# A change to a kernel

A Trainium2 kernel in raw Bass. Each change is traced through the code before it is run; then its result is given, and at the end why.

## The inputs

From the reference program:

~~~python
D_MODEL = 1024
BATCH = 1
SEQ = 1024
DEPTH = 1
HEAD_DIM = 64
ATTN_HEADS = 8
ATTN_W = ATTN_HEADS * HEAD_DIM
CONV_W = 256
MEM_HEADS = 4
MEM_W = MEM_HEADS * HEAD_DIM
MIX_W = ATTN_W + CONV_W + MEM_W
N_MEM = 256
DILATED_PATTERNS = ((128, 1), (512, 4), (2048, 16))
ROPE_THETA = 500000.0
ROT_DIM = HEAD_DIM // 4
CONV_K = 31
FFN_CONV_K = 3
D_FF = 2816
IN_COLS = 3 * ATTN_W + 2 * CONV_W + MEM_W
SPLITS = (ATTN_W, 2 * ATTN_W, 3 * ATTN_W, 3 * ATTN_W + 2 * CONV_W)
NORM_EPS = 1e-6
NEG_INF = -1e30
GRID_W = 64
CTX_LEN = 256
ROPE_THETA_2 = 10000.0
F32 = jnp.float32
A_HEADS = 4
A_QK = HEAD_DIM
A_V = 2 * HEAD_DIM
A_QBLOCK = 128
B_HEADS = 4
B_DK = HEAD_DIM // 2
B_DV = HEAD_DIM
B_GATE_RANK = 16
B_GATE_TAU = 16.0
B_CHUNK = 64
C_HEADS = 4
C_DH = HEAD_DIM
NA_ROWS = 8
NA_COLS = 16
A_WIDTH = A_HEADS * A_V
B_WIDTH = B_HEADS * B_DV
C_WIDTH = C_HEADS * C_DH
MIX_WIDTH = A_WIDTH + B_WIDTH + C_WIDTH
IN_WIDTH = sum(IN_SIZES)
N_GROUPS = 4
EXPERTS_PER_GROUP = 8
TOP_K = 2
def setup_inputs(seed=0):
    out = dict(first_inputs(seed))
    for name, value in second_inputs(seed + 1).items():
        if name != "x":
            out[name + "_2"] = value
    return out
def setup_inputs(seed=0):
    import zlib
    import numpy as np
    out = dict(_drawn_inputs(seed))
    spreads = {}
    factors = {'mix_norm_g': 5.757,
     'mem_norm_g': 8.0,
     'q_norm_g': 8.0,
     'k_norm_g': 8.0,
     'mq_norm_g': 8.0,
     'mk_norm_g': 8.0,
     'conv_dw_b': 4.134,
     'conv_ln_g': 5.199,
     'conv_ln_b': 6.263,
     'ffn_norm_g': 3.53,
     'ffn_dw_b': 3.458,
     'b_mod_2': 2.802,
     'norm1_g_2': 8.0,
     'norm2_g_2': 5.651,
     'diff_lambda_2': 4.728,
     'diff_sub_g_2': 43.133,
     'gla_w_decay_2': 3.892,
     'gla_b_decay_2': 8.0,
     'gla_norm_g_2': 8.0,
     'na_rel_bias_2': 64.0,
     'b_router_group_2': 8.0,
     'b_router_expert_2': 27.761,
     'final_g_2': 8.823}
    for name, (base, spread) in spreads.items():
        noise = np.random.default_rng([zlib.crc32(name.encode()), seed]).standard_normal(out[name].shape)
        drawn = base * np.exp(spread * noise) if base else spread * noise
        out[name] = jnp.asarray(drawn.astype(out[name].dtype))
    for name, factor in factors.items():
        out[name] = (out[name] * factor).astype(out[name].dtype)
    return out
~~~

## The kernel

This version passes the check below. Parts that the changes do not touch are left out, as marked.

~~~python
from contextlib import ExitStack
import numpy as np
import concourse.bass as bass
from concourse import mybir
F32 = mybir.dt.float32
I32 = mybir.dt.int32
U32 = mybir.dt.uint32
U8 = mybir.dt.uint8
ACT = mybir.ActivationFunctionType
ALU = mybir.AluOpType
AX = mybir.AxisListType
P = 128
T = 1024
D = 1024
KD = D // P
NMEM = 256
NCTX = 256
FF = 2816
KF = FF // P
BANK = 512
EPS = 1e-6
NEG = -1e30
SCALE = 64.0 ** -0.5
class Phase:
# ... lines 25 to 32 left out
    def sb(self, name, shape, dt=F32):
        return self.ctx.enter_context(self.nc.sbuf_tensor(f"{self.tag}_{name}", shape, dt))
    def ps(self, name, shape, dt=F32):
        return self.ctx.enter_context(self.nc.psum_tensor(f"{self.tag}_{name}", shape, dt))
    def sem(self, name):
        self.sems.append(self.nc.alloc_semaphore(f"{self.tag}_{name}"))
        return self.sems[-1]
class Steps:
    def __init__(self, eng, sem):
        self.eng, self.sem, self.n, self.i, self.k = eng, sem, 0, None, 0
# ... lines 43 to 47 left out
    def done(self, ins):
        ins.then_inc(self.sem, 1)
        if self.i is None:
            self.n += 1
            self.eng.wait_ge(self.sem, self.n)
        else:
            self.k += 1
            self.eng.wait_ge(self.sem, self.i * self.per + (self.n + self.k))
# ... lines 56 to 59 left out
def cols(ap):
    return [ap[:, k, :] for k in range(ap.shape[1])]
# ... lines 62 to 79 left out
        for dst, src, sem in self.copies:
            sp.dma_start(dst, src).then_inc(sem, 16)
def head_norm(nc, tag, cst, x, gain, blk=64, eps_rows=None, gate=None, ahead=None):
# ... lines 83 to 176 left out
def attention(nc, tag, cst, pairs, q, keys, v, KT, bias=None, diff=None, window=None, scratch=None, ahead=None, scale_q=False,
# ... lines 178 to 180 left out
    I = pairs * tiles
# ... lines 182 to 197 left out
    with Phase(nc, tag) as ph:
# ... lines 199 to 227 left out
        def slot(t, x):
            if window is None:
                return x
            return window[t][x] - first_tile(t // 4) if x < seen - 2 else x + 1
        with nc.Block() as block:
# ... lines 233 to 325 left out
            def _(act):
# ... lines 327 to 334 left out
                def keep(i, g):
# ... lines 336 to 341 left out
                    for a, b in zip(cuts, cuts[1:]):
                        ins = nc.scalar.activation(
# ... lines 344 to 358 left out
            def _(dve):
                st = Steps(dve, step)
                V = nc.vector
                def top(i, u):
# ... lines 363 to 369 left out
                    if bias is not None:
                        b = bias[1](dve, bias_ready, m, u, t)
                        ins = V.tensor_tensor_reduce(p, s, b, 1.0, 3.0e38, ALU.add, ALU.min, low)
                    else:
                        ins = V.tensor_scalar(p, s, 1.0 if diff is None else -SCALE, 3.0e38, ALU.mult, ALU.min, accum_out=low)
# ... lines 375 to 406 left out
def near_biases(near, tab, made, near_in):
    classes = [(0, 8, 0), (1, 6, 0), (2, 4, 1), (6, 2, 2), (7, 0, 2)]
    first = [c[0] for c in classes]
    def of(t):
        return max(x for x in range(5) if first[x] <= t)
# ... lines 412 to 429 left out
def front(nc, din, cst, pack, vec, vecs, n, proj, conv, km, v, vm, spare):
# ... lines 431 to 438 left out
    half = 15
    with Phase(nc, tag) as ph:
# ... lines 441 to 457 left out
        S = ph.ps("S", [P, T])
# ... lines 459 to 470 left out
        x_squared, sum_added, scaled, tile_done, dve_kept, act_kept, S_ready, S_free, M_ready, M_free = (ph.sem(s) for s in (
# ... lines 472 to 481 left out
        def wait_kept(eng, j):
            if kept_by_act[j]:
                eng.wait_ge(act_kept, sum(kept_by_act[:j + 1]))
            else:
                eng.wait_ge(dve_kept, j + 1 - sum(kept_by_act[:j + 1]))
# ... lines 487 to 491 left out
        with nc.Block() as block:
# ... lines 493 to 536 left out
            def _(pe):
                def begin(j):
                    if j < 16:
                        pe.wait_ge(w_ready[j % R], 16 * (j // R + 1))
                    if j >= 2:
                        wait_kept(pe, j - 2)
# ... lines 543 to 671 left out
            def _(act):
# ... lines 673 to 681 left out
                def root(b):
# ... lines 683 to 686 left out
                    else:
# ... lines 688 to 690 left out
                        for a in (0, BANK):
                            g = a // 16
                            ins = nc.scalar.activation(roots[g:g + r, {"q": 0, "k": 1, "m": 0}[b], a:a + BANK],
                                                       M[g:g + r, a:a + BANK], ACT.Sqrt, bias=cst["eps"][g:g + r], scale=1.0 / 64)
                        ins.then_inc(rooted, 1)
                    act.wait_ge(rooted, {"q": 1, "k": 2, "m": 3, "km": 4}[b])
                    act.sem_inc(M_free, 1)
# ... lines 698 to 714 left out
                act.sem_inc(M_free, 1)
                act.wait_ge(S_ready, S_no["rstd"] + 1)
                nc.scalar.activation(rstd[:], S[:], ACT.Copy).then_inc(rstd_ready, 1)
                act.wait_ge(rstd_ready, 1)
                act.sem_inc(S_free, 1)
# ... lines 720 to 736 left out
                act.sem_inc(M_free, 1)
# ... lines 738 to 740 left out
                for c in range(2):
                    act.wait_ge(centred, c + 1)
                    nc.scalar.activation(lnsq[:, c, :], conv[:, c, :], ACT.Square).then_inc(ln_squared, 1)
                act.wait_ge(S_ready, S_no["mrstd"] + 1)
                nc.scalar.activation(mrstd[:], S[:, 0:NMEM], ACT.Copy).then_inc(mrstd_ready, 1)
                act.wait_ge(mrstd_ready, 1)
                act.sem_inc(S_free, 1)
# ... lines 748 to 751 left out
                act.sem_inc(S_free, 1)
# ... lines 753 to 769 left out
            def _(dve):
                st = Steps(dve, step)
                V = nc.vector
                def keep(j):
                    kind, c = tiles[j]
                    dve.wait_ge(tile_done, j + 1)
                    if kind == "p":
                        V.tensor_tensor(proj[:, c, :], acc[:, j % 2, :], rstd[:], ALU.mult).then_inc(dve_kept, 1)
                    else:
                        V.tensor_tensor(km[:, c, :], acc[:, j % 2, 0:NMEM], mrstd[:], ALU.mult).then_inc(dve_kept, 1)
# ... lines 780 to 784 left out
                def convolve(c, x0, x1):
# ... lines 786 to 792 left out
                    if x1 == 30:
                        dve.sem_inc(conved, 1)
# ... lines 795 to 814 left out
                def invert(b):
# ... lines 816 to 819 left out
                    for a in (0, BANK):
                        g = a // 16
                        r = roots[g:g + (4 if b == "m" else 8), {"q": 0, "k": 1, "m": 0}[b], a:a + BANK]
                        ins = V.reciprocal(r, r)
                    ins.then_inc(inverted, 1)
                def norm(b, i):
# ... lines 826 to 829 left out
                    ins = V.scalar_tensor_tensor(out=x, in0=src, scalar=gain, in1=x, op0=ALU.mult, op1=ALU.mult)
                    ins.then_inc(normed, 1)
                    dve.wait_ge(normed, H_no[b, i] + 1)
                    if b != "km" or i == 1:
                        dve.sem_inc(S_free, 1)
# ... lines 835 to 840 left out
                for k in range(KD):
                    dve.wait_ge(x_in[k], 16)
                    dve.wait_ge(x_squared, k + 1)
                    V.tensor_scalar(n[:, k, :], n[:, k, :], vecs["mix_g"][:, k:k + 1], None, ALU.mult).then_inc(scaled, 1)
                    if k == 0:
                        dve.sem_inc(sum_added, 1)
# ... lines 847 to 852 left out
                for g in (0, 32):
                    ins = V.tensor_copy(heads[g:g + 8], cst["ident"][g:g + 8, g:g + 8].unsqueeze(2).broadcast_to([8, 8, 64]))
                ins.then_inc(heads_ready, 1)
# ... lines 856 to 898 left out
                dve.sem_inc(S_free, 1)
# ... lines 900 to 924 left out
                norm("m", 0)
                norm("m", 1)
                invert("km")
# ... lines 928 to 934 stand in the diff
    items = [("po", j) for j in range(n_po)] + [("f", 0, 0), ("tok",), ("f", 0, 1), ("rstd",)]
    pos = {x: p for p, x in enumerate(items)}
    by_act = [x[0] in ("tok", "rstd") for x in items]
    with Phase(nc, tag) as ph:
        low = V[:, KF * P:KF * P + 4 * T].rearrange("p (k t) -> p k t", k=4)
# ... lines 940 to 942 left out
        sq = up[:, 1, 0:2 * T].rearrange("p (a t) -> p a t", a=2)
        ssum = rstd = ph.sb("ssum", [P, T])
        tok = ph.sb("tok", [P, TT])
# ... lines 946 to 951 stand in the diff
        ring = ph.ps("ring", [P, 4, T])
        banks = ring[:].rearrange("p r (a n) -> p (r a) n", a=2)
        B = [[x[:, :, y * BANK:(y + 1) * BANK] for y in range(2)] for x in (low, high[:])]
        tsum = [h[:, 2 * a:2 * a + 2, :].rearrange("p a (b n) -> p (a b) n", b=2) for a in range(4)]
        p1, u2 = (low[:, k, BANK:2 * BANK] for k in range(2))
        end = KF * P + 4 * T
        wsum = [[V[:, a * BANK:(a + 1) * BANK] for a in range(4)],
                [low[:, 2, BANK:2 * BANK], V[:, 4 * BANK:5 * BANK], low[:, 3, BANK:2 * BANK], V[:, end:end + BANK]]]
        wsum = [[x.rearrange("p (k n) -> p k n", k=4) for x in row] for row in wsum]
        up_ready = [ph.sem("up_ready0"), ph.sem("up_ready1")]
# ... lines 962 to 967 stand in the diff
            if by_act[p]:
                eng.wait_ge(act_kept, sum(by_act[:p + 1]))
            else:
                eng.wait_ge(dve_kept, p + 1 - sum(by_act[:p + 1]))
# ... lines 972 to 978 stand in the diff
            w = up[:, i % 2, 0:W].rearrange("p (k s n) -> p k s n", k=KD, s=2)
            return w[:, 4 * half:4 * half + 4, s, :]
        def wait_product_kept(eng, i, j):
# ... lines 982 to 985 left out
        with nc.Block() as block:
            @block.sync
            def _(sp):
                def load_up(i):
                    if i == 1:
                        sp.wait_ge(sum_added, KD)
                    if i >= 2:
                        sp.wait_ge(hid_done, i - 1)
# ... lines 994 to 1000 stand in the diff
                    sp.dma_start(h_dram[:, k, :], h[:, k, :]).then_inc(h_stored, 16)
                for i in range(1, n_up):
                    load_up(i)
                sp.wait_ge(done, product_done(n_up - 1, 2))
                sp.dma_start(w_down, din["w_down"][0]).then_inc(down_ready, 16)
                sp.wait_ge(done, product_done(n_up - 1, 6))
                sp.dma_start(h[:], h_dram).then_inc(h_back, 16)
# ... lines 1008 to 1023 stand in the diff
                    for t in range(TT):
                        mm = nc.tensor.matmul(slot(("tok",))[:, t:t + 1], ssum[:, t * P:(t + 1) * P], cst["ones"][:, 0:1],
                                              start=True, stop=True)
                    mm.then_inc(tok_ready, 1)
                def spread():
                    begin(("rstd",))
                    pe.wait_ge(tok_inverted, 1)
                    for a in (0, BANK):
                        mm = nc.tensor.matmul(slot(("rstd",))[:, a:a + BANK], cst["ones"],
# ... lines 1033 to 1035 left out
                for s in range(2):
                    x = ("f", 0, s)
                    begin(x)
                    for a in (0, BANK):
                        if a:
                            (token_sums, spread)[s]()
                        for k in range(KD):
                            if (s, a) == (0, 0):
                                pe.wait_ge(scaled, k + 1)
                            mm = nc.tensor.matmul(slot(x)[:, a:a + BANK], up[:, 0, (2 * k + s) * P:(2 * k + s + 1) * P],
                                                  n[k][:, a:a + BANK], start=(k == 0), stop=(k == KD - 1))
                    mm.then_inc(done, 1)
                for i in range(1, n_up):
                    pe.wait_ge(up_ready[i % 2], 16 * (i // 2 + 1))
                    s1, s2, s3, s4 = wsum[i % 2]
                    products = [(quarter(i, 0, 0), B[0][0]), (quarter(i, 0, 1), B[1][0]), (s2, tsum[1]), (s3, tsum[2]),
                                (s1, tsum[0]), (s4, B[1][1]), (quarter(i, 1, 1), tsum[3])]
                    for j, (wj, bj) in enumerate(products):
# ... lines 1054 to 1060 left out
                            if i == 1:
                                pe.wait_ge(tsum_ready, 1)
                        for k in range(4):
                            mm = nc.tensor.matmul(bank(i, j), wj[:, k, :], bj[:, k, :], start=(k == 0), stop=(k == 3))
# ... lines 1065 to 1071 stand in the diff
                    nc.scalar.activation(ssum[:] if k == 0 else sq[:, k % 2, :], h[:, k, :], ACT.Square).then_inc(squared, 1)
                act.wait_ge(tok_ready, 1)
                nc.scalar.activation(tok[:], slot(("tok",))[:, 0:TT], ACT.Sqrt, bias=cst["eps"], scale=1.0 / D).then_inc(act_kept, 1)
                act.wait_ge(rstd_ready, 1)
                nc.scalar.activation(rstd[:], slot(("rstd",)), ACT.Copy).then_inc(act_kept, 1)
                for i in range(n_up):
                    taps = up[:, i % 2, W:W + 8]
                    if i:
# ... lines 1080 to 1082 left out
                        nc.scalar.activation(p1, bank(i, 0), ACT.Copy).then_inc(p1_kept, 1)
                    for s in range(2):
                        if i:
                            act.wait_ge(raw_ready, 2 * (i - 1) + s + 1)
                        else:
                            wait_kept(act, pos["f", i, s])
# ... lines 1089 to 1096 left out
            def _(dve):
                st = Steps(dve, step)
                V_ = nc.vector
                def add_square(k):
                    dve.wait_ge(squared, k + 1)
                    if k == 0:
                        dve.sem_inc(sum_added, 1)
# ... lines 1104 to 1117 stand in the diff
                V_.tensor_tensor(diag, cst["ident"].unsqueeze(1).broadcast_to([P, TT, P]),
                                 tok[:].unsqueeze(2).broadcast_to([P, TT, P]), ALU.mult).then_inc(tok_inverted, 1)
                dve.wait_ge(h_stored, 16 * KD)
                st.done(V_.tensor_tensor(tsum[0], B[0][1], B[0][0], ALU.subtract))
                st.done(V_.tensor_tensor(tsum[1], B[1][1], tsum[0], ALU.subtract))
                V_.tensor_tensor(tsum[2], B[1][1], B[0][1], ALU.subtract)
                V_.tensor_tensor(tsum[3], tsum[1], B[1][0], ALU.subtract).then_inc(tsum_ready, 1)
                dve.wait_ge(tsum_ready, 1)
                dve.wait_ge(act_kept, 2)
                def weight_sums(i):
                    s1, s2, s3, s4 = wsum[i % 2]
# ... lines 1129 to 1131 left out
                    st.done(V_.tensor_tensor(s1, quarter(i, 1, 0), quarter(i, 1, 1), ALU.add))
                    st.done(V_.tensor_tensor(s2, s1, quarter(i, 0, 0), ALU.subtract))
                    V_.tensor_tensor(s3, quarter(i, 0, 0), quarter(i, 1, 0), ALU.subtract)
                    V_.tensor_tensor(s4, quarter(i, 0, 1), s2, ALU.subtract).then_inc(wsum_ready, 1)
                def assemble(i):
# ... lines 1137 to 1141 left out
                    def kept(ins, j):
                        ins.then_inc(product_kept, 1)
                        dve.wait_ge(product_kept, 6 * (i - 1) + j)
                    dve.wait_ge(p1_kept, i)
                    kept(add(raw[:, 0, first], 1, p1), 1)
                    kept(add(u2, 2, p1), 2)
                    kept(add(p1, 3, u2), 3)
                    st.done(add(u2, 4, u2))
                    kept(add(raw[:, 1, last], 4, p1), 4)
                    if i + 1 < n_up:
                        weight_sums(i + 1)
                    kept(add(raw[:, 0, last], 5, u2), 5)
                    V_.tensor_tensor(raw[:, 0, :], raw[:, 0, :], rstd[:], ALU.mult).then_inc(raw_ready, 1)
                    kept(add(raw[:, 1, first], 6, p1, ALU.subtract), 6)
                    V_.tensor_tensor(raw[:, 1, :], raw[:, 1, :], rstd[:], ALU.mult).then_inc(raw_ready, 1)
                for i in range(n_up):
                    taps = up[:, i % 2, W:W + 8]
                    if i:
# ... lines 1160 to 1166 stand in the diff
                        dve.wait_ge(middle, 2 * i + s + 1)
                        st.done(V_.scalar_tensor_tensor(out=y[:, s, 1:T], in0=raw[:, s, 0:T - 1],
                                                        scalar=taps[:, 4 * s:4 * s + 1], in1=y[:, s, 1:T], op0=ALU.mult,
# ... lines 1170 to 1173 left out
                        if s == 0:
                            dve.sem_inc(conved, 1)
                    dve.wait_ge(silu_done, i + 1)
                    V_.tensor_tensor(hidden[:, i, :], y[:, 0, :], y[:, 1, :], ALU.mult).then_inc(hid_done, 1)
def down_and_in(nc, din, vecs, cst, h, hidden, V, w_down, down_ready, mod, gains, pr, pc, v2, vr, h_dram, h_back):
# ... lines 1179 to 1185 left out
    pos = {x: p for p, x in enumerate(tiles)}
    first_q, first_r = n_fd, n_fd + len(order)
    with Phase(nc, tag) as ph:
# ... lines 1189 to 1207 left out
        d_ready = [down_ready, ph.sem("d_ready1")]
        ph.sems.append(down_ready)
# ... lines 1210 to 1213 left out
        done, dve_kept, act_kept, c_done, multiplied, summed, gains_ready, squared, sum_added, step = (ph.sem(s) for s in (
            "done", "dve_kept", "act_kept", "c_done", "multiplied", "summed", "gains_ready", "squared", "sum_added", "step"))
        tok_ready, tok_root, tok_inverted, spread, scaled, normed = (ph.sem(s) for s in (
# ... lines 1217 to 1220 left out
        def wait_kept(eng, p):
            if p < n_fd:
                eng.wait_ge(dve_kept, p + 1 if p < n_fd - 1 else n_fd + 1)
            else:
                eng.wait_ge(act_kept, p - n_fd + 1)
        with nc.Block() as block:
            @block.sync
            def _(sp):
# ... lines 1229 to 1231 left out
                def load_down(j):
                    sp.dma_start(wd[j % 2], din["w_down"][j]).then_inc(d_ready[j % 2], 16)
# ... lines 1234 to 1236 left out
                def swap(y):
                    c = turned[y]
                    wait_kept(sp, pos["q", c])
# ... lines 1240 to 1247 left out
                for j in range(n_fd):
# ... lines 1249 to 1257 left out
                    if j < n_fd - 1:
                        sp.wait_ge(dve_kept, j + 1)
                        sp.dma_start(h_dram[:, j, :], h[:, j, :]).then_inc(h_stored, 16)
                    else:
                        for x in range(2):
                            sp.wait_ge(dve_kept, j + 1 + x)
                            sp.dma_start(h_dram[:, j, x * BANK:(x + 1) * BANK], h[:, j, x * BANK:(x + 1) * BANK]).then_inc(
# ... lines 1265 to 1288 left out
            def _(pe):
                def begin(x):
                    if pos[x] >= 2:
                        wait_kept(pe, pos[x] - 2)
                    return acc[:, pos[x] % 2, :]
# ... lines 1294 to 1325 left out
                def half(y, x, at_k=None, then=None):
# ... lines 1327 to 1340 left out
                half(0, 1).then_inc(done, 1)
                half(1, 1).then_inc(done, 1)
# ... lines 1343 to 1372 left out
            def _(act):
# ... lines 1374 to 1381 left out
                def square(k):
                    act.wait_ge(dve_kept, k + 1)
# ... lines 1384 to 1390 left out
                def shift(x):
                    for k in range(KD):
                        act.wait_ge(scaled, KD * x + k + 1)
                        hx = h[:, k, x * BANK:(x + 1) * BANK]
                        nc.scalar.activation(hx, hx, ACT.Identity, bias=mod[:, k, 0:1]).then_inc(normed, 1)
                def keep(c):
                    act.wait_ge(done, pos["q", c] + 1)
                    ins = nc.scalar.activation(pr[:, c, :], acc[:, pos["q", c] % 2, 0:T], ACT.Silu if c >= 15 else ACT.Copy)
                    if c < 8:
                        ins = nc.scalar.activation(pc[:, c, :], acc[:, pos["q", c] % 2, T:T + NCTX], ACT.Copy)
                    ins.then_inc(act_kept, 1)
# ... lines 1402 to 1408 left out
                for x in range(2):
                    act.wait_ge(dve_kept, n_fd + x)
# ... lines 1411 to 1434 left out
                for c, t in rows:
                    p = pos["r", c, t]
                    act.wait_ge(done, p + 1)
                    if c == 0:
                        ins = nc.scalar.activation(v2[:, t, 0:BANK], acc[:, p % 2, 0:BANK], ACT.Copy)
                    else:
                        nc.scalar.activation(v2[:, t, BANK:768], acc[:, p % 2, 0:256], ACT.Copy)
                        ins = nc.scalar.activation(vr[:, t, :], acc[:, p % 2, 256:BANK], ACT.Copy)
                    ins.then_inc(act_kept, 1)
            @block.vector
            def _(dve):
# ... lines 1446 to 1456 left out
                def add_square(k):
                    dve.wait_ge(squared, k + 1)
                    if k == 0:
                        dve.sem_inc(sum_added, 1)
                    else:
                        V_.tensor_tensor(ssum[:], ssum[:], sq[:, k % 2, :], ALU.add).then_inc(sum_added, 1)
                        dve.wait_ge(sum_added, k + 1)
                def normalize(x):
# ... lines 1465 to 1470 left out
                    for k in range(KD):
# ... lines 1472 to 1476 left out
                        V_.scalar_tensor_tensor(out=hx, in0=hx, scalar=a1[:, k:k + 1], in1=X[:, x, :], op0=ALU.mult,
                                                op1=ALU.mult).then_inc(scaled, 1)
# ... lines 1479 to 1553 left out
BR = 96
# ... lines 1555 to 1564 left out
def gla_and_out(nc, tag, cst, vecs, din, h, h_dram, gate2, others, w, dec_in, wb, xb, pr, pc, rows, V):
# ... lines 1566 to 1574 left out
    with Phase(nc, tag) as ph:
# ... lines 1576 to 1583 left out
        S = ph.sb("S", [P, 2, C, 4 * 64])
# ... lines 1585 to 1602 left out
        scaled, args, powers, weighed, keys_ready, turned, kT_ready, decays, qe_ready = (ph.sem(s) for s in (
# ... lines 1604 to 1618 left out
        with nc.Block() as block:
# ... lines 1620 to 1748 left out
            def _(act):
# ... lines 1750 to 1762 left out
                for d in range(2):
                    end = sums[:, d, 0:T].rearrange(chunk, t=P)[:, :, (P - 1 if d == 0 else 0)]
                    ins = nc.scalar.activation(decay[:, d, :], end, ACT.Exp, scale=1.0 / 16)
# ... lines 1766 to 1770 left out
                def keep(n):
                    m = GLA_HALVES[n - 1]
                    for u in range(4):
# ... lines 1774 to 1776 left out
                        for r in range(0, P, m):
                            to = r ^ m
                            ins = nc.scalar.activation(at_unit(u // 2, u % 2)[r:r + m, :, to:to + m],
# ... lines 1780 to 1809 left out
            def _(dve):
# ... lines 1811 to 1826 left out
                def arguments(n):
                    m = GLA_HALVES[n - 1]
                    nb = T // (2 * m)
                    half = "p (n h m) -> p n h m"
                    F, B = f.rearrange(half, h=2, m=m), b.rearrange(half, h=2, m=m)
# ... lines 1832 to 1842 left out
                def keep(n):
# ... lines 1844 to 1847 left out
                    for u in range(4):
# ... lines 1849 to 1851 left out
                        if n == 0:
                            ins = V_.scalar_tensor_tensor(out=dst, in0=src, scalar=2.0, in1=mask, op0=ALU.mult, op1=ALU.mult)
                        else:
                            kept_until(dve, 4 * n + u - 4)
                            ins = V_.copy_predicated(dst, mask, src)
                        ins.then_inc(kept_dve, 1)
                def state(j):
# ... lines 1859 to 1862 left out
                    if i == 0:
                        ins = V_.tensor_copy(S[:, d, c, :], u)
                    else:
                        before = c - 1 if d == 0 else c + 1
                        dve.wait_ge(u_used, j - 1)
                        ins = V_.scalar_tensor_tensor(out=S[:, d, c, :], in0=S[:, d, before, :],
# ... lines 1869 to 1938 left out
def route(nc, tag, cst, vecs, din, h, mixed, wb, big, V, mod, a2, r, h2_dram, wu, u_ready, xb, x_ready):
# ... lines 1940 to 1943 left out
    with Phase(nc, tag) as ph:
# ... lines 1945 to 1956 left out
        lg, pen, le, cand, both, cumx = (carve(TT, x) for x in (36, E_, E_, E_, E_, E_))
# ... lines 1958 to 1969 left out
        S = ph.ps("S", [P, 2, BANK])
# ... lines 1971 to 1977 left out
        done, half_done, added, squared, sum_added, logits_ready, logits_kept, logits_turned, summed, rooted, rstd_ready = (ph.sem(s) for s in (
            "done", "half_done", "added", "squared", "sum_added", "logits_ready", "logits_kept", "logits_turned", "summed", "rooted", "rstd_ready"))
# ... lines 1980 to 1982 left out
        with nc.Block() as block:
# ... lines 1984 to 2058 left out
                nc.tensor.matmul(pre_ps, cst["before"], both.rearrange("p t e -> p (t e)"), start=True, stop=False)
# ... lines 2060 to 2066 left out
            def _(act):
                for j in range(n - 1):
# ... lines 2069 to 2072 left out
                    if j == 2:
                        act.wait_ge(row_made, 1)
                        nc.scalar.activation(r["gate5"][0:BR], S[0:BR, :, 0:4 * BR], ACT.Copy)
                        for g in range(GR):
                            ins = nc.scalar.activation(r["gate5"][BR:P, :, g * P:(g + 1) * P], S[BR:P, :, 4 * BR:BANK], ACT.Copy)
# ... lines 2078 to 2109 left out
            def _(dve):
# ... lines 2111 to 2114 left out
                def add_square(k):
                    dve.wait_ge(squared, k + 1)
                    if k == 0:
                        dve.sem_inc(sum_added, 1)
                    else:
                        V_.tensor_tensor(ssum, ssum, sq[:, k % 2, :], ALU.add).then_inc(sum_added, 1)
                        dve.wait_ge(sum_added, k + 1)
# ... lines 2122 to 2216 left out
                V_.tensor_copy(r["slot"], slotf)
                dve.wait_ge(ids_ready, 1)
                V_.tensor_copy(r["ids"][:, 0:NB], ids_ps).then_inc(ids_kept, 1)
def experts(nc, tag, cst, din, r, ids, h2_dram, y_dram, y_filled, wu, u_ready, xb, x_ready, y, hid, a2, shift):
# ... lines 2221 to 2223 left out
    with Phase(nc, tag) as ph:
# ... lines 2225 to 2243 left out
        with nc.Block() as block:
# ... lines 2245 to 2350 left out
            def _(act):
                nb = used(act)
                for s, n in ((stored[0], 16 * PARTS), (stored[1], 16 * PARTS), (xT_ready, 1), (silu_done, 1)):
                    act.sem_inc(s, n)
                def keep_x(i, u):
                    act.wait_ge(turned, i * 2 + (u + 2))
                    act.wait_ge(up_done, i * 2 + (u + 1))
                    for k in range(KD):
                        ins = nc.scalar.activation(xT[:, u, k, :], x_ps[:, k, 0:BR], ACT.Identity, bias=shift[:, k:k + 1],
                                                   scale=a2[:, k:k + 1])
                    ins.then_inc(xT_ready, 1)
# ... lines 2362 to 2391 left out
                act.sem_inc(y_kept, 1)
            @block.vector
            def _(dve):
                nb = used(dve)
                dve.sem_inc(hid_ready, 1)
                dve.sem_inc(hT_ready, 1)
                dve.sem_inc(y_kept, 1)
# ... lines 2399 to 2426 left out
                dve.sem_inc(hid_ready, 1)
def combine(nc, tag, cst, r, y_dram, h, out):
    NF, NX, NS = 3, 3, 4
    with Phase(nc, tag) as ph:
# ... lines 2431 to 2438 left out
        summed, mixed, squared, rooted, inverted, finished, gates_ready, step = (ph.sem(s) for s in (
            "summed", "mixed", "squared", "rooted", "inverted", "finished", "gates_ready", "step"))
        low, pg = ph.sb("low", [P, TT]), ph.sb("pg", [P, TT])
        with nc.Block() as block:
            @block.gpsimd
            def _(pool):
                for t in range(TT):
                    if t >= NF:
                        pool.wait_ge(mixed, t - NF + 1)
# ... lines 2448 to 2452 left out
            def _(pe):
                def residual(t):
                    if t >= NS:
                        pe.wait_ge(mixed, t - NS + 1)
# ... lines 2457 to 2472 left out
            def _(dve):
                def mix(t):
# ... lines 2475 to 2477 left out
                    nc.vector.scalar_tensor_tensor(out=x[:, t % NX, :], in0=f[:, t % NF, 1, :],
                                                   scalar=r["gate"][:, 1, t:t + 1],
                                                   in1=x_ps[:, t % NS].rearrange("p a n -> p (a n)"), op0=ALU.mult,
                                                   op1=ALU.add).then_inc(mixed, 1)
# ... lines 2482 to 2502 left out
            def _(act):
                for t in range(TT):
                    act.wait_ge(mixed, t + 1)
# ... lines 2506 to 2516 left out
def second_block(nc, din, cst, vecs, h, mod, neg_lam, sub_g, pr, pc, v2, vr, o2_first):
    with ExitStack() as ctx:
            def sb(name, shape, dt=F32):
                return ctx.enter_context(nc.sbuf_tensor(name, shape, dt))
# ... lines 2521 to 2534 left out
def experts_block(nc, din, cst, vecs, h, h_dram, mod, a2, big, pc, vr, V, w_o2, dec_in, y_dram, y_filled, out, stack):
    with ExitStack() as outer:
        def keep(name, shape, dt=F32):
            return outer.enter_context(nc.sbuf_tensor(name, shape, dt))
        h2_dram = nc.dram_tensor("h2_dram", (T, D), F32).ap()
        slot, gates = keep("slot", [P, 2, TT], I32), keep("gates", [P, 2, TT])
# ... lines 2541 to 2549 left out
        with nc.sbuf_tensor("wb", [P, KD, 2 * P], F32) as wb:
# ... lines 2551 to 2563 left out
    before = np.triu(np.ones((P, P)), 1).astype(f)
# ... lines 2565 to 2594 left out
def program(nc, din, out, upto=99):
    small, tables = constants()
    with ExitStack() as ctx:
        def sb(name, shape, dt=F32):
            return ctx.enter_context(nc.sbuf_tensor(name, shape, dt))
        width = sum(a.shape[1] for a in small.values())
        pack = sb("pack", [P, width])
        cst, o = {}, 0
# ... lines 2603 to 2606 left out
        vecs, o = {}, 0
# ... lines 2608 to 2612 left out
        h_dram = nc.dram_tensor("h_dram", (P, KD, T), F32).ap()
        y_filled, x_back, h_back, down_ready = (nc.alloc_semaphore(x) for x in ("y_filled", "x_back", "h_back", "down_ready"))
# ... lines 2615 to 2617 left out
        with ExitStack() as stack:
            def inner(name, shape, dt=F32):
                return stack.enter_context(nc.sbuf_tensor(name, shape, dt))
            big = inner("big", [P, KF, T])
            proj, conv = big[:, 0:14, :], big[:, 14:16, :]
# ... lines 2623 to 2625 left out
            front(nc, din, cst, pack, vec, vecs, h, proj, conv, km, v, vm, big[:, 21, :])
            if upto == 1:
                return
            with nc.sbuf_tensor("dil", [P, 1920], F32) as dil, nc.semaphore("dil_in") as dil_in:
# ... lines 2630 to 2639 left out
                attention(nc, "a1", cst, 4, proj[:, 4:8, :], [(proj[:, 8:12, :], T)], v, T // P, bias=(None, dilated),
                          second=h[:].rearrange("p k t -> p (k t)"))
            V = inner("V", [P, (TT + 2) * 768])
            with ExitStack() as short:
                w_po = Weights(nc, lambda name, shape: short.enter_context(nc.sbuf_tensor(name, shape, F32)), "po",
# ... lines 2645 to 2652 stand in the diff
            flat = big[:].rearrange("p a n -> p (a n)")
            pr = big[:, 0:17, :]
            pc = flat[:, 17 * T:19 * T].rearrange("p (a n) -> p a n", a=8)
            vr = flat[:, 19 * T:19 * T + (TT + 2) * 256].rearrange("p (t n) -> p t n", n=256)
            v2 = V[:].rearrange("p (t n) -> p t n", n=768)
            down_and_in(nc, din, vecs, cst, h, big, V, V[:, 0:KF * P], down_ready, mod, (a1[:], ac[:], a2[:], shc[:]), pr, pc, v2,
                        vr, h_dram, h_back)
# ... lines 2660 to 2666 left out
            second_block(nc, din, cst, vecs, h, mod, neg_lam, sub_g[:], pr, pc, v2, vr, o2_first)
            experts_block(nc, din, cst, vecs, h, h_dram, mod, a2[:], big, pc, vr, V, (w_o2, w_o2_ready), dec_in, y_dram, y_filled, out, stack)
VECS = [("mix_g", KD), ("mem_g", KD), ("ffn_g", KD), ("q_g", 10), ("mk_g", 2),
# ... lines 2670 to 2672 left out
def lay_out(x):
    def col(a):
        return a.reshape(-1, P).T
    def wtiles(w):
        K, M = w.shape[0] // P, w.shape[1] // P
        return w.reshape(K, P, M, P).transpose(2, 1, 0, 3).reshape(M, P, K * P)
# ... lines 2679 to 2682 left out
    v = {"mix_g": col(x["mix_norm_g"][0]), "mem_g": col(x["mem_norm_g"][0]), "ffn_g": col(x["ffn_norm_g"][0]),
         "q_g": np.stack([np.tile(x[g][0], 2) for g, m in (("q_norm_g", 4), ("k_norm_g", 4), ("mq_norm_g", 2))
                          for _ in range(m)], axis=1),
         "mk_g": np.stack([np.tile(x["mk_norm_g"][0], 2)] * 2, axis=1),
         "cv_w": x["conv_dw_w"][0].T.reshape(2, P, 31).transpose(1, 0, 2).reshape(P, 62),
         "cv_b": col(x["conv_dw_b"][0]), "ln_g": col(x["conv_ln_g"][0]), "ln_b": col(x["conv_ln_b"][0])}
    d = {"pack": np.concatenate(list(small.values()), axis=1), "dilated": tables["dilated"],
         "x": x["x"][0].T.reshape(KD, P, T).transpose(1, 0, 2),
         "mem": x["mem"][0].T.reshape(KD, P, NMEM).transpose(1, 0, 2),
         "positions": x["positions"][0],
# ... lines 2693 to 2699 stand in the diff
    more(x, d, v, tables, col, wtiles, wrows)
    d["vec"] = np.concatenate([v[name] for name, _ in VECS], axis=1)
    return {k: np.ascontiguousarray(a) for k, a in d.items()}
def more(x, d, v, tables, col, wtiles, wrows):
    w = x["w_in_2"][0]
    at_ = dict(zip(("qa", "ka", "va", "qb", "kb", "vb", "rb", "gb", "qn", "kn", "vn"),
                   np.split(w, np.cumsum((512, 512, 512, 128, 128, 256, 256, 32, 256, 256)), axis=1)))
    pad = np.zeros((D, 96), w.dtype)
    d["w_in2"] = wtiles(np.concatenate([at_["ka"], at_["kn"], at_["kb"], at_["gb"], pad, at_["qa"], at_["qn"],
                                        at_["qb"], at_["rb"]], axis=1))
    d["w_v2"] = wrows(np.concatenate([at_["va"], at_["vn"], at_["vb"]], axis=1))
# ... lines 2711 to 2720 left out
    d["gla_masks"] = np.stack([((i // (2 * m_) == j // (2 * m_)) & (i // m_ != j // m_)).astype(np.uint8) for m_ in GLA_HALVES],
                              axis=1)
# ... lines 2723 to 2744 left out
    din = {k: nc.dram_tensor(f"in_{k}", a.shape, mybir.dt.from_np(a.dtype), kind="ExternalInput").ap()
           for k, a in arrays.items()}
# ... lines 2747 to 2751 left out
~~~

## The check

Each version is built for the chip and then run in the instruction-level simulator with its race detector on. The run must end, and the outputs must be finite and agree with the reference within bounds. A version can fail by a data race, a semaphore race, a deadlock, NaN or inf, wrong values, a read of memory that it has not written, or a refusal by the build. The simulator fills memory that was never written with NaN and refuses most reads of bytes that still belong to an earlier tile.

## Change 1, to the kernel above

~~~diff
--- before.py
+++ after.py
@@ -928,7 +928,7 @@
                 rope(1)
                 norm("km", 0)
                 norm("km", 1)
-def mid(nc, din, vecs, cst, h, mixed, hidden, po, V, w_down, down_ready, x_back, h_dram, h_back):
+def mid(nc, din, vecs, cst, h, hidden, po, V, w_down, down_ready, x_back, h_dram, h_back):
     tag = "fm"
     W = KD * 2 * P
     n_po, n_up = KD, KF
@@ -946,6 +946,14 @@
         wp, wp_ready = po.w, po.ready
         ph.sems += wp_ready
         flat = wp[:].rearrange("p r k n -> p (r k n)")
+        mixed = [hidden[:, 4:8, :], hidden[:, 12:16, :]]
+        po_B = [[x[:, :, y * BANK:(y + 1) * BANK] for y in range(2)] for x in mixed]
+        po_T = [hidden[:, x:x + 2, :].rearrange("p a (b n) -> p (a b) n", b=2) for x in (8, 10, 16, 18)]
+        po_S = [[hidden[:, 2 * x + y // 2, y % 2 * BANK:(y % 2 + 1) * BANK].rearrange("p (k n) -> p k n", k=4) for y in range(4)]
+                for x in range(2)]
+        po_P = [hidden[:, 20, x * BANK:(x + 1) * BANK] for x in range(2)]
+        po_U = [hidden[:, 21, x * BANK:(x + 1) * BANK] for x in range(2)]
+        first_half, last_half = slice(0, BANK), slice(BANK, T)
         raw = flat[:, 0:2 * T].rearrange("p (s t) -> p s t", s=2)
         y = flat[:, 2 * T:4 * T].rearrange("p (s t) -> p s t", s=2)
         diag = flat[:, 0:T].rearrange("p (t n) -> p t n", t=TT)
@@ -962,6 +970,7 @@
         done, dve_kept, act_kept, scaled, squared, sum_added, tok_ready, tok_inverted, rstd_ready, step = (ph.sem(s) for s in (
             "done", "dve_kept", "act_kept", "scaled", "squared", "sum_added", "tok_ready", "tok_inverted", "rstd_ready", "step"))
         middle, conved, silu_done, hid_done = (ph.sem(s) for s in ("middle", "conved", "silu_done", "hid_done"))
+        po_done, po_kept, po_tsum, po_wsum, po_first = (ph.sem(s) for s in ("po_done", "po_kept", "po_tsum", "po_wsum", "po_first"))
         h_stored, tsum_ready, wsum_ready, p1_kept, product_kept, raw_ready = (ph.sem(s) for s in (
             "h_stored", "tsum_ready", "wsum_ready", "p1_kept", "product_kept", "raw_ready"))
         def wait_kept(eng, p):
@@ -972,7 +981,11 @@
         def slot(x):
             return ring[:, pos[x] % 4, :]
         def product_done(i, j):
-            return n_po + 2 + 7 * (i - 1) + j + 1
+            return 2 + 7 * (i - 1) + j + 1
+        def po_bank(m, j):
+            return banks[:, (7 * m + j + 4) % 8, :]
+        def po_quarter(m, tile, half):
+            return wp[:, (2 * m + tile) % 4, 4 * half:4 * half + 4, :]
         def bank(i, j):
             return banks[:, (7 * (i - 1) + j) % 8, :]
         def quarter(i, s, half):
@@ -994,7 +1007,7 @@
                     sp.dma_start(up[:, i % 2], din["w_up"][i]).then_inc(up_ready[i % 2], 16)
                 load_up(0)
                 for j in range(4, n_po):
-                    sp.wait_ge(done, j - 3)
+                    sp.wait_ge(po_done, 7 * (j // 2 - 1))
                     sp.dma_start(wp[:, j % 4], din["w_out"][j].rearrange("p (k n) -> p k n", k=KD)).then_inc(wp_ready[j % 4], 16)
                 for k in range(KD):
                     sp.wait_ge(dve_kept, k + 1)
@@ -1008,16 +1021,30 @@
             @block.tensor
             def _(pe):
                 def begin(x):
-                    if pos[x] >= 4:
-                        wait_kept(pe, pos[x] - 4)
-                for j in range(n_po):
-                    pe.wait_ge(wp_ready[j % 4], 16 * (j // 4 + 1))
-                    begin(("po", j))
-                    for a in (0, BANK):
-                        for k in range(KD):
-                            mm = nc.tensor.matmul(slot(("po", j))[:, a:a + BANK], wp[:, j % 4, k, :], mixed[k][:, a:a + BANK],
-                                                  start=(k == 0), stop=(k == KD - 1))
-                    mm.then_inc(done, 1)
+                    if x == ("f", 0, 0):
+                        pe.wait_ge(po_kept, 7 * (n_po // 2 - 1) + 1)
+                        pe.wait_ge(po_first, n_po // 2)
+                    else:
+                        pe.wait_ge(dve_kept, n_po)
+                for m in range(n_po // 2):
+                    for j in (2 * m, 2 * m + 1):
+                        pe.wait_ge(wp_ready[j % 4], 16 * (j // 4 + 1))
+                    s1, s2, s3, s4 = po_S[m % 2]
+                    products = [(po_quarter(m, 0, 0), po_B[0][0]), (s4, po_B[1][1]), (po_quarter(m, 0, 1), po_B[1][0]),
+                                (s1, po_T[0]), (s3, po_T[2]), (s2, po_T[1]), (po_quarter(m, 1, 1), po_T[3])]
+                    for j, (wj, bj) in enumerate(products):
+                        if m and j < 3 and (m, j) != (1, 0):
+                            pe.wait_ge(po_kept, 7 * (m - 1) + (0, 1, 6)[j])
+                        if m and j == 1:
+                            pe.wait_ge(po_first, m)
+                        if j == 1:
+                            pe.wait_ge(po_wsum, m + 1)
+                        if m == 0 and j >= 3:
+                            pe.wait_ge(po_tsum, (1, 2, 3, 4)[j - 3])
+                        for k in range(4):
+                            mm = nc.tensor.matmul(po_bank(m, j), wj[:, k, :], bj[:, k, :], start=(k == 0),
+                                                  stop=(k == 3))
+                        mm.then_inc(po_done, 1)
                 def token_sums():
                     begin(("tok",))
                     pe.wait_ge(sum_added, KD)
@@ -1065,7 +1092,15 @@
                         mm.then_inc(done, 1)
             @block.scalar
             def _(act):
+                def keep_first(m):
+                    act.wait_ge(po_done, 7 * m + 1)
+                    nc.scalar.activation(po_P[m % 2], po_bank(m, 0), ACT.Copy).then_inc(po_first, 1)
+                keep_first(0)
                 for k in range(KD):
+                    if k % 2 == 0 and k // 2 + 1 < n_po // 2:
+                        if k >= 2:
+                            act.wait_ge(dve_kept, k)
+                        keep_first(k // 2 + 1)
                     act.wait_ge(dve_kept, k + 1)
                     if k >= 3:
                         act.wait_ge(sum_added, k - 1)
@@ -1104,14 +1139,52 @@
                     else:
                         V_.tensor_tensor(ssum[:], ssum[:], sq[:, k % 2, :], ALU.add).then_inc(sum_added, 1)
                         dve.wait_ge(sum_added, k + 1)
+                def po_sums(m):
+                    s1, s2, s3, s4 = po_S[m % 2]
+                    A = [[po_quarter(m, x, y) for y in range(2)] for x in range(2)]
+                    for j in (2 * m, 2 * m + 1):
+                        dve.wait_ge(wp_ready[j % 4], 16 * (j // 4 + 1))
+                    st.done(V_.tensor_tensor(s1, A[1][0], A[1][1], ALU.add))
+                    st.done(V_.tensor_tensor(s2, s1, A[0][0], ALU.subtract))
+                    V_.tensor_tensor(s3, A[0][0], A[1][0], ALU.subtract)
+                    V_.tensor_tensor(s4, A[0][1], s2, ALU.subtract).then_inc(po_wsum, 1)
+                po_sums(0)
+                for out_, in0, in1, n_ in ((po_T[0], po_B[0][1], po_B[0][0], 1), (po_T[2], po_B[1][1], po_B[0][1], 2),
+                                           (po_T[1], po_B[1][1], po_T[0], 3), (po_T[3], po_T[1], po_B[1][0], 4)):
+                    V_.tensor_tensor(out_, in0, in1, ALU.subtract).then_inc(po_tsum, 1)
+                    dve.wait_ge(po_tsum, n_)
                 dve.wait_ge(x_back, 16)
-                for k in range(n_po):
-                    dve.wait_ge(done, k + 1)
-                    V_.tensor_tensor(h[:, k, :], slot(("po", k)), h[:, k, :], ALU.add).then_inc(dve_kept, 1)
-                    dve.wait_ge(dve_kept, k + 1)
-                    V_.tensor_scalar(n[k], h[:, k, :], vecs["ffn_g"][:, k:k + 1], None, ALU.mult).then_inc(scaled, 1)
-                    if k:
-                        add_square(k - 1)
+                u, v = po_U
+                for m in range(n_po // 2):
+                    ca, cb = 2 * m, 2 * m + 1
+                    h11, h12, h21, h22 = (h[:, c, x] for c in (ca, cb) for x in (first_half, last_half))
+                    def of(j):
+                        dve.wait_ge(po_done, 7 * m + j + 1)
+                        return po_bank(m, j)
+                    def kept(ins, j):
+                        ins.then_inc(po_kept, 1)
+                        dve.wait_ge(po_kept, 7 * m + j)
+                    kept(V_.tensor_tensor(h11, of(0), h11, ALU.add), 1)
+                    kept(V_.tensor_tensor(h11, of(2), h11, ALU.add), 2)
+                    if m + 1 < n_po // 2:
+                        po_sums(m + 1)
+                    dve.wait_ge(po_first, m + 1)
+                    kept(V_.tensor_tensor(u, of(5), po_P[m % 2], ALU.add), 3)
+                    kept(V_.tensor_tensor(v, of(4), u, ALU.add), 4)
+                    st.done(V_.tensor_tensor(u, of(3), u, ALU.add))
+                    st.done(V_.tensor_tensor(h22, h22, v, ALU.add))
+                    kept(V_.tensor_tensor(h22, of(3), h22, ALU.add), 5)
+                    st.done(V_.tensor_tensor(h12, h12, u, ALU.add))
+                    kept(V_.tensor_tensor(h12, of(1), h12, ALU.add), 6)
+                    dve.sem_inc(dve_kept, 1)
+                    V_.tensor_scalar(n[ca], h[:, ca, :], vecs["ffn_g"][:, ca:ca + 1], None, ALU.mult).then_inc(scaled, 1)
+                    st.done(V_.tensor_tensor(h21, h21, v, ALU.add))
+                    kept(V_.tensor_tensor(h21, h21, of(6), ALU.subtract), 7)
+                    dve.sem_inc(dve_kept, 1)
+                    V_.tensor_scalar(n[cb], h[:, cb, :], vecs["ffn_g"][:, cb:cb + 1], None, ALU.mult).then_inc(scaled, 1)
+                    if m:
+                        add_square(ca - 1)
+                    add_square(ca)
                 add_square(KD - 1)
                 dve.wait_ge(act_kept, 1)
                 st.done(V_.reciprocal(tok[:], tok[:]))
@@ -1160,7 +1233,7 @@
                         assemble(i)
                     for s in range(2):
                         if i == 0:
-                            dve.wait_ge(done, n_po + s + 1)
+                            dve.wait_ge(done, s + 1)
                             V_.tensor_tensor(raw[:, s, :], slot(("f", i, s)), rstd[:], ALU.mult).then_inc(dve_kept, 1)
                             if s == 1:
                                 weight_sums(1)
@@ -2645,8 +2718,7 @@
                                din["w_out"], KD, KD)
                 x_again = Loads([(h[:], din["x"], x_back)], w_po)
                 attention(nc, "am", cst, 2, proj[:, 12:14, :], [(km, NMEM)], vm, NMEM // P, ahead=x_again)
-                mixed = cols(proj[:, 4:8, :]) + cols(conv) + cols(proj[:, 12:14, :])
-                mid(nc, din, vecs, cst, h, mixed, big, w_po, V, V[:, 0:KF * P], down_ready, x_back, h_dram, h_back)
+                mid(nc, din, vecs, cst, h, big, w_po, V, V[:, 0:KF * P], down_ready, x_back, h_dram, h_back)
             if upto == 2:
                 return
             modulation_scalars(nc, "mi", cst, vecs, neg_lam[:], sub_g[:])
@@ -2693,7 +2765,7 @@
          "w_in": wtiles(np.concatenate([w_in[:, 1536:2048], w_in[:, 0:1024], w_in[:, 2048:2304]], axis=1)),
          "w_v": wrows(w_in[:, 1024:1536]),
          "w_km": wtiles(x["w_mem_kv"][0][:, 0:256]), "w_vm": wrows(x["w_mem_kv"][0][:, 256:512]),
-         "w_out": wtiles(x["w_out"][0]), "w_down": wtiles(x["w_down"][0])}
+         "w_out": wtiles(np.concatenate([x["w_out"][0][0:512], x["w_out"][0][768:1024], x["w_out"][0][512:768]], axis=0)), "w_down": wtiles(x["w_down"][0])}
     up = x["w_up"][0].reshape(KD, P, 2, KF, P).transpose(3, 1, 0, 2, 4).reshape(KF, P, KD * 2 * P)
     taps = np.concatenate([x["ffn_dw_w"][0], x["ffn_dw_b"]], axis=0).reshape(4, 2, KF, P).transpose(2, 3, 1, 0)
     d["w_up"] = np.concatenate([up, taps.reshape(KF, P, 8)], axis=2)
~~~

### Trace

1. Hunks in order.
 - `mid` loses the parameter `mixed`. It gains views of `hidden` (= `big`): `mixed` 4:8 and 12:16, `po_T` 8:12 and 16:20, `po_S` 0:4, `po_P` 20, `po_U` 21.
 - Five semaphores are new: `po_done`, `po_kept`, `po_tsum`, `po_wsum`, `po_first`.
 - `product_done` drops `n_po`; `po_bank` and `po_quarter` are new.
 - The `wp` reload waits on `po_done`. `begin` gets new waits. PE runs 4 groups of 7 products.
 - ACT gains `keep_first`. DVE gains `po_sums`, the T sums and the assembly. The f tiles wait `done >= s + 1`.
 - The caller drops `mixed`, and the `w_out` rows are reordered.

2. Algebra. s1=A21+A22, s2=s1-A11, s3=A11-A21, s4=A12-s2; T0=B12-B11, T1=B22-T0, T2=B22-B12, T3=T1-B21. The products are A11·B11, s4·B22, A12·B21, s1·T0, s3·T2, s2·T1, A22·T3. DVE forms h11+=p0+p2, u=p5+p0, v=u+p4, h22+=v+p3, h12+=u+p3+p1, h21+=v-p6. This is the Winograd form with correct signs.

3. Row order. The old operand order was proj 4:8, conv (big 14:16), proj 12:14. The new second half is big 12:16, so memory rows come before conv rows. `w_out` becomes rows 0:512, 768:1024, 512:768, which matches.

4. Are the borrowed `hidden` slices dead? The projection order puts the conv inputs at 0:4, q at 4:8, k at 8:12 and memory q at 12:14; both attentions precede `mid`. Lines 2623-2625, which may carve 16:21, are left out. Every new slice is written before its read: `po_T` and `po_S` by DVE, `po_P` by ACT, `po_U` by DVE. FFN `hidden[:, i]` writes follow DVE's wait for `po_done` 28, so PE has finished with them.

5. PSUM banks, `(7*m + j + 4) % 8`. m=0: 4,5,6,7,0,1,2. m=1: 3,4,5,6,7,0,1. m=2: 2,3,4,5,6,7,0. m=3: 1 through 7.
 - (1,0) uses fresh bank 3 and needs no wait. (1,1) reuses bank 4: `po_kept` 1 and `po_first` 1 cover both readers of p0. (1,2) reuses bank 5: `po_kept` 6 covers p1, and also p2 (2), p5 (3), p4 (4) and p3 (5), so j=3..6 are safe.
 - (2,0) reuses bank 2, last read for p6: wait 7. (3,0) reuses bank 1, which held (1,6): wait 14.
 - f(0,0) takes banks 0 and 1. Bank 0 was (2,6), kept 21; bank 1 was (3,0), kept 22 and first 4. `begin` waits 22 and 4. The other slots wait `dve_kept` 8, which follows kept 28.

6. Weight ring. Reloads j=4,5 wait `po_done` 7 and j=6,7 wait 14. Does DVE still read the old tiles in `po_sums`? Product 1 of that group waited `po_wsum`, set by s4 after s1, s2 (each waited for) and s3 (earlier on DVE's strict FIFO). So the reload is behind DVE too, and behind the 16-valued waits on `wp_ready`. The 32-valued waits come from the second loads alone.

7. `po_S` reuse. `po_sums(m+1)` runs after `of(2)` of group m, that is `po_done` 7m+3, so group m-1 has left that buffer. PE waits `po_wsum` m+1 at j=1, before any s operand. The T waits 1,2,3,4 at j=3..6 match DVE's order T0,T2,T1,T3 against operands T0,T2,T1,T3.

8. Deadlock walk.
 - m=0: PE needs only loads, `po_wsum` 1 and T sums. DVE's `add_square(0)` needs `squared` 1, behind `keep_first(1)`, which needs `po_done` 8. Product (1,0) has no DVE wait beyond those, so it arrives.
 - m=1: (1,1) and (1,2) need `po_wsum` 2 and `po_kept` 6, both from DVE's m=0. `add_square(2)` needs `squared` 3, behind `keep_first(2)` (`po_done` 15), and (2,0) needs kept 7.
 - m=2: ACT k=3 needs `sum_added` 2, k=4 needs 3 and `po_done` 22; all are available.
 - m=3: k=5, 6, 7 need sums 4, 5, 6, from add_square 3, 4, 5. Nothing cycles.

9. DVE dependencies. u, v and each h block are followed by `kept` or `st.done`, which wait. The unwaited `n` writes touch other memory. `dve.sem_inc(dve_kept, 1)` follows the waits for kept 6 and kept 7, when tiles ca and cb are complete, so the stores and squares read final data. Counts reach 8 before the f tile's ninth, as `wait_kept` expects. Each tensor-tensor has at most one PSUM input.

10. `po_P` reuse. `keep_first(2)` and `keep_first(3)` wait `dve_kept` 2 and 4, after DVE's reads of groups 0 and 1; DVE reads only after `po_first` m+1.

11. Can ACT's `keep_first(m)` and DVE's `of(0)` read one bank at once? The Trainium skill's PSUM page counts a ScalarE read with a VectorE read on one bank and quadrant as a collision. For m=1, DVE first passed `squared` 1, and ACT's FIFO puts `keep_first(1)` ahead of square 0. For m=2, `squared` 3 follows `keep_first(2)`; for m=3, `squared` 5 follows `keep_first(3)`. These are ordered. For m=0 both wait only on `po_done` 1. DVE first runs four 512-wide sums and four 2048-wide sums, at about 2 µs per 2048-wide fp32 op by the vector page, plus the `x_back` wait; ACT reads as soon as four matmuls end. The reads lie apart in time, with no semaphore between them. Both are reads, so values do not depend on the order.

12. `done` now starts at the f tiles: 1, 2, then `product_done(1, 0)` = 3. The printed waits agree. Lines 982-985, 1054-1060 and 1137-1141 are left out. No SBUF is added.

13. Weighing: algebra, banks, reloads and waits close. The riskiest access is the m=0 pair of reads on bank 4, which only a strict ordering check on reads would flag; later groups close through `squared`. PE's overwrite closes by `pe.wait_ge(po_first, m)`. A pass is the likelier forecast, with a bank conflict next.

Verdict before the run: it passes the check (chance of passing: 73 in 100).

### Result

The version failed with a data race.

~~~text
PsumBankConflict: PSUM bank conflict (core 0): DVE READ(fm_ring) and the earlier Activation READ(fm_ring) both use PSUM bank 4, partitions 0-31, and nothing orders them: the earlier instruction is Activation instruction #308 and engine DVE is only synchronized with Activation instructions through #307.
Prior Instruction I-4585 : ACT Activation wait:S[fm_po_done]>=1 out=[dt.float32@big_set+20480:[[22528, 128], [1, 512]]] in=[dt.float32@fm_ring_set+2048:[[4096, 128], [1, 512]], 0, 1, 0] func=ActivationFunctionType.Copy  update:S[fm_po_first]++1
Current Instruction I-4875 : DVE TensorTensor wait:S[fm_po_done]>=1 out=[dt.float32@h_set:[[8192, 128], [1, 512]]] in=[dt.float32@fm_ring_set+2048:[[4096, 128], [1, 512]], dt.float32@h_set:[[8192, 128], [1, 512]]] op=AluOpType.add  update:S[fm_po_kept]++1
~~~

## Trying a fix

Step 11 found this pair. On bank 4, Activation #308 is `keep_first(0)`; DVE's I-4875 is the `h11` add with `of(0)`. Both wait only for `fm_po_done` 1, and DVE knows Activation through #307. `po_first` must be waited for before `of(0)`, not after `of(2)`.

~~~diff
--- before.py
+++ after.py
@@ -1165,9 +1165,9 @@
                         ins.then_inc(po_kept, 1)
                         dve.wait_ge(po_kept, 7 * m + j)
+                    dve.wait_ge(po_first, m + 1)
                     kept(V_.tensor_tensor(h11, of(0), h11, ALU.add), 1)
                     kept(V_.tensor_tensor(h11, of(2), h11, ALU.add), 2)
                     if m + 1 < n_po // 2:
                         po_sums(m + 1)
-                    dve.wait_ge(po_first, m + 1)
                     kept(V_.tensor_tensor(u, of(5), po_P[m % 2], ALU.add), 3)
                     kept(V_.tensor_tensor(v, of(4), u, ALU.add), 4)
~~~

The moved wait puts DVE's read of each group's product 0 behind the ACT copy that increments `po_first`, and it still covers the later read of `po_P`. No deadlock follows: `keep_first(0)` needs only `po_done` 1, and later groups already pass `squared` behind their copy. No count or space changes. The remaining risk is a second fault in the reused banks, the aliases of `hidden` or left-out lines, since the run stopped at its first conflict. Chance of passing: 87 in 100.

The patched version passed the check.

The pass confirms that waiting for `po_first` before `of(0)` closes the reported pair and uncovers no second fault in this check; the patched version was not run on a chip. The patch cures the fault. In group 0 it gives up the freedom of DVE's first two adds and `po_sums(1)` to run beside ACT's copy. In groups 1 to 3 the moved wait adds no order, since `squared` already gave it. Another mend would be to wait for `po_first` there and add the SBUF copy `po_P[m % 2]` in place of `of(0)`, which leaves ACT as the only reader of product 0.

## Why change 1 failed

The deciding rule is on the Trainium skill's PSUM page: two engines on one bank and quadrant must be ordered, a ScalarE read against a VectorE read included.

Before the change the `po` slots had one reader, DVE. ACT squared `h[:, k, :]` from SBUF after `dve_kept`. The change gave product 0 a second reader.

On a chip an overlap would raise PSUM_COLLISION and mostly give wrong data. In the failing version DVE runs eight sums and waits for `x_back` first, so overlap looks unlikely, but no line excludes it; not run.

The trace in hindsight. Step 11 found the exact pair and then let it go: "The reads lie apart in time, with no semaphore between them. Both are reads, so values do not depend on the order." An estimated duration was taken for an ordering, although the check runs a race detector and the step itself saw no semaphore between the reads. The second sentence is false by the same PSUM page that the step cites: colliding reads mostly return wrong data. Step 13 then played the pair down as something "only a strict ordering check on reads would flag".

For m=0 no wait on a semaphore that ACT sets precedes DVE's first add. The older `assemble` shows a safe form: `dve.wait_ge(p1_kept, i)`, then `add(raw[:, 0, first], 1, p1)`, reading the SBUF copy.

The deciding counts of step 5 hold on a recount, as does step 11's ordering of groups 1 to 3.

To carry over. When a change gives a PSUM bank a second reader on another engine in the same quadrant, find a semaphore wait, or a chain of them, that orders the two readers for every trip, the first included; a common wait on the producer, or a gap in estimated time, does not order one reader against the other.
